# A change to a kernel

A Trainium2 kernel in raw Bass. Each change is traced through the code before it is run; then its result is given, and at the end why.

## The inputs

From the reference program:

~~~python
D_MODEL = 1024
BATCH = 1
SEQ = 1024
DEPTH = 1
DEC_BATCH = 8
DEC_SEQ = 4
PAST_LEN = 4096
PAGE_SIZE = 128
POOL_WINDOWS = (2, 4, 8, 16)
N_POOL_GROUPS = len(POOL_WINDOWS)
POOL_WIDTH = D_MODEL // 2
POOL_GROUP = POOL_WIDTH // N_POOL_GROUPS
POOL_HIST = max(POOL_WINDOWS) - 1
ATTN_GROUPS = ((128, 1), (512, 4), (2048, 16))
N_ATTN_GROUPS = len(ATTN_GROUPS)
HEAD_DIM = 64
HEADS_PER_GROUP = D_MODEL // 256
GROUP_WIDTH = HEADS_PER_GROUP * HEAD_DIM
ROPE_THETA = 10000.0
QB = 128
D_FF = 11 * D_MODEL // 4
CONV_W = 3
RMS_EPS = 1e-6
GATE_OFF = POOL_WIDTH + 3 * N_ATTN_GROUPS * GROUP_WIDTH
IN_WIDTH = GATE_OFF + 2 * D_MODEL
kernel_name = 'hybrid_pool_dilated_attn_convffn_step'
_drawn_inputs = setup_inputs
def setup_inputs(seed: int = 0) -> dict:
    key = jax.random.key(seed)
    ks = iter(jax.random.split(key, 32))
    def nrm(shape, scale):
        return scale * jax.random.normal(next(ks), shape, jnp.float32)
    wb = [min(w, PAST_LEN) for w, _ in ATTN_GROUPS]
    kvs = (DEPTH, DEC_BATCH)
    hd = (HEADS_PER_GROUP, HEAD_DIM)
    return {
        'x_prompt': nrm((BATCH, SEQ, D_MODEL), 1.0),
        'x_sample': nrm((DEC_BATCH, DEC_SEQ, D_MODEL), 1.0),
        'state_pool': nrm((DEPTH, DEC_BATCH, POOL_HIST, POOL_WIDTH), 1.0),
        'cache_k_w128': nrm(kvs + (wb[0],) + hd, 1.0),
        'cache_v_w128': nrm(kvs + (wb[0],) + hd, 1.0),
        'cache_k_w512': nrm(kvs + (wb[1],) + hd, 1.0),
        'cache_v_w512': nrm(kvs + (wb[1],) + hd, 1.0),
        'cache_k_w2048': nrm(kvs + (wb[2],) + hd, 1.0),
        'cache_v_w2048': nrm(kvs + (wb[2],) + hd, 1.0),
        'state_ffn_conv': nrm((DEPTH, DEC_BATCH, CONV_W - 1, 2 * D_FF), 1.0),
        'norm_mix_pre': 1.0 + nrm((DEPTH, D_MODEL), 0.05),
        'norm_mix_post': 1.0 + nrm((DEPTH, D_MODEL), 0.05),
        'norm_ffn_pre': 1.0 + nrm((DEPTH, D_MODEL), 0.05),
        'norm_ffn_post': 1.0 + nrm((DEPTH, D_MODEL), 0.05),
        'w_in': nrm((DEPTH, D_MODEL, IN_WIDTH), D_MODEL ** -0.5),
        'b_gate': nrm((DEPTH, 2 * D_MODEL), 0.1),
        'pool_w': nrm((DEPTH, N_POOL_GROUPS, POOL_GROUP, POOL_GROUP), POOL_GROUP ** -0.5),
        'pool_scale': 1.0 + nrm((DEPTH, POOL_WIDTH), 0.1),
        'w_branch_pool': nrm((DEPTH, POOL_WIDTH, D_MODEL), POOL_WIDTH ** -0.5),
        'w_branch_attn': nrm((DEPTH, GROUP_WIDTH, D_MODEL), GROUP_WIDTH ** -0.5),
        'w_out': nrm((DEPTH, D_MODEL, D_MODEL), D_MODEL ** -0.5),
        'ffn_w_up': nrm((DEPTH, D_MODEL, 2 * D_FF), D_MODEL ** -0.5),
        'ffn_conv_w': nrm((DEPTH, CONV_W, 2 * D_FF), CONV_W ** -0.5),
        'ffn_conv_b': nrm((DEPTH, 2 * D_FF), 0.02),
        'ffn_w_down': nrm((DEPTH, D_FF, D_MODEL), D_FF ** -0.5),
    }
def setup_inputs(seed=0):
    import zlib
    import numpy as np
    out = dict(_drawn_inputs(seed))
    spreads = {}
    factors = {'ffn_conv_b': 3.542}
    for name, (base, spread) in spreads.items():
        noise = np.random.default_rng([zlib.crc32(name.encode()), seed]).standard_normal(out[name].shape)
        drawn = base * np.exp(spread * noise) if base else spread * noise
        out[name] = __import__('jax').numpy.asarray(drawn.astype(out[name].dtype))
    for name, factor in factors.items():
        out[name] = (out[name] * factor).astype(out[name].dtype)
    return out
~~~

## The kernel

This version passes the check below. Parts that the changes do not touch are left out, as marked.

~~~python
from contextlib import ExitStack
import numpy as np
import concourse.bass as bass
from concourse import mybir
F32 = mybir.dt.float32
F32R = mybir.dt.float32r
ALU = mybir.AluOpType
ACT = mybir.ActivationFunctionType
AX_X = mybir.AxisListType.X
P = 128
D = 1024
KC = D // P
# ... lines 13 to 15 left out
T = TP + TS
# ... lines 17 to 27 left out
FC = F // P
FM, DQ = FC // 2, D // 2
# ... lines 30 to 70 left out
def build(nc, io):
    ctx = ExitStack()
    with ctx:
# ... lines 74 to 248 left out
        row_sum = sb("row_sum", [P, 4, DQ])
# ... lines 250 to 253 left out
        cact = [sb("cact0", [P, T])]
# ... lines 255 to 261 left out
        cact.append(sb("cact1", [P, T]))
# ... lines 263 to 271 left out
        def operand(offset, row, at_row):
            width = [P, at_row + 2, row]
            kinds = (("stage", F32), ("hi", F32R), ("lo", F32R))
            return [at(offset + 4 * 2 * row * i)(f"down_{kind}_{offset}", [P, 2, row], dt)[:, :, 0:DQ] for i, (kind, dt) in enumerate(kinds)]
        d_slots = [operand(offset, row, 0) for offset, row in ((Z, T), (Y, T), (HT + 8704, DQ), (HT + 20992, DQ), (TW, DQ), (TW + 24 * DQ, DQ))]
# ... lines 277 to 284 left out
        s_left = at(Z + 4 * HALF)("s_left", [TS, DQ])
# ... lines 286 to 306 left out
        asum = nc.dram_tensor("asum", (FM, P, 4, DQ), F32, kind="Internal").ap()
# ... lines 308 to 350 left out
        const_in = sem("const_in")
# ... lines 352 to 354 left out
        ident_in = sem("ident_in")
# ... lines 356 to 450 left out
        conv_done = [sem(f"conv_done{s}") for s in range(2)]
        gelu_done = sem("gelu_done")
        act_ready = sem("act_ready")
# ... lines 454 to 479 left out
        pair_step, row_step, row_out = par_turned, ident_in, const_in
        PAIR_STEP, ROW_STEP, ROW_OUT = 1, 16, 16 * 8
# ... lines 482 to 493 left out
        def _(sp):
# ... lines 495 to 717 left out
            def load_down(s):
                n, m = divmod(s, FM)
                even, odd = acts[2 * m * P:(2 * m + 1) * P, :], acts[(2 * m + 1) * P:(2 * m + 2) * P, :]
                rows, weights = ((even[:, 0:DQ], w_dn[2 * m][:, 0:DQ]), (odd[:, 0:DQ], w_dn[2 * m + 1][:, 0:DQ]),
                                 (asum[m, :, 1, :], wsum[m, :, 1, DQ:D]), (asum[m, :, 2, :], wsum[m, :, 0, DQ:D]),
                                 (asum[m, :, 0, :], wsum[m, :, 0, 0:DQ]), (asum[m, :, 3, :], w_dn[2 * m + 1][:, DQ:D]),
                                 (odd[:, DQ:TP], wsum[m, :, 1, 0:DQ]))[n]
# ... lines 725 to 728 left out
                elif n == 2:
                    sp.wait_ge(row_out, ROW_OUT + 16 * (m + 1))
# ... lines 731 to 754 left out
            for s in range(NWD, NDOWN):
# ... lines 756 to 761 left out
                if s == 2 * FM:
                    sp.wait_ge(row_step, ROW_STEP + 4 * FM)
# ... lines 764 to 781 left out
        def _(pool):
# ... lines 783 to 852 left out
                pool.wait_ge(sv_in[0], 16 * (b + 1))
                if b >= 1:
                    pool.wait_ge(c_done, b + 1)
                if b >= 2:
                    pool.wait_ge(s_lo, LO0 + b - 1)
                pool.tensor_tensor(acc[:, :, :].rearrange("p t (h d) -> p t h d", d=DH),
                                   vt[0][:, 0:1, :].rearrange("p t (h d) -> p t h d", d=DH).to_broadcast([P, NT, NH, DH]),
                                   weights(0).rearrange("p (t h) -> p t h", h=NH).unsqueeze(3).to_broadcast([P, NT, NH, DH]),
                                   ALU.mult).then_inc(s_pv, 1)
                for g in range(1, NG):
                    pool.wait_ge(sv_in[g], 16 * (b + 1))
                    v = vt[g][:, :, :].rearrange("p t (h d) -> p (t h) d", d=DH)
                    pool.tensor_tensor(v, v, weights(g).unsqueeze(2).to_broadcast([P, NT * NH, DH]), ALU.mult).then_inc(s_mul, 1)
                    pool.wait_ge(s_mul, MUL0 + 2 * b + g)
                    pool.wait_ge(s_pv, NG * (b + 1) + g)
                    pool.tensor_tensor(acc[:, :, :], acc[:, :, :], vt[g][:, :, :], ALU.add).then_inc(s_pv, 1)
            pool.memset(pick[:, :].bitcast(F32), 0.0).then_inc(pool_set, 1)
            pool.wait_ge(pool_set, 2)
            pool.memset(pick[:, NB:NB + 1].bitcast(F32), 1.0).then_inc(pool_set, 1)
            pool.wait_ge(s_oT, 1)
            pool.dma_start(ats, oacc[:, :]).then_inc(ats_out, 16)
            pool.wait_ge(s_pT_out, 1)
            for b in range(NB):
                cached_values(b)
            def sums(f):
                x11, x12, x21, x22 = (tw_stage[a][:, h * HK:(h + 1) * HK, :] for a in range(2) for h in range(2))
                pool.wait_ge(w_lo, f * 7 + (U0 - 1))
                pool.wait_ge(wq_in[1][0], f * 16 + (WQ0[1] + 16))
                pool.wait_ge(wq_in[1][1], f * 16 + (WQ0[1] + 16))
                pool.tensor_tensor(ws_sum[0][:, :, :], x21, x22, ALU.add).then_inc(w_sum, 1)
                pool.wait_ge(wq_in[0][0], f * 16 + (WQ0[0] + 16))
                pool.wait_ge(w_sum, f * 4 + (U0 + 1))
                pool.tensor_tensor(ws_sum[1][:, :, :], ws_sum[0][:, :, :], x11, ALU.subtract).then_inc(w_sum, 1)
                pool.tensor_tensor(ws_sum[2][:, :, :], x11, x21, ALU.subtract).then_inc(w_sum, 1)
                pool.wait_ge(w_lo, f * 7 + U0)
                pool.wait_ge(wq_in[0][1], f * 16 + (WQ0[0] + 16))
                pool.wait_ge(w_sum, f * 4 + (U0 + 2))
                pool.tensor_tensor(ws_sum[3][:, :, :], x12, ws_sum[1][:, :, :], ALU.subtract).then_inc(w_sum, 1)
            def second_half(i):
                n = ORDER[i]
                a, b = max(n * P - HALF, 0), n * P + tile_of(n)[1] - HALF
                pool.wait_ge(t_step, U0 + 2 * HALF_TILES.index(i) + 2)
                pool.tensor_tensor(t_sum[3][:, :, a:b], t_sum[2][:, :, a:b], h1[:, 0:HK, a:b], ALU.subtract)
                pool.tensor_tensor(t_sum[4][:, :, a:b], h1[:, HK:KC, a:b], t_sum[2][:, :, a:b], ALU.subtract).then_inc(t_sums, 1)
            def pair_sums(m):
                b = PAIR_BUF[m]
                w11, w12, w21, w22 = (w_pair[b][:, x, c * DQ:(c + 1) * DQ] for x in range(2) for c in range(2))
                pool.wait_ge(pair_in[b], PAIR_IN[b] + 32 * pairs_in(m))
                pool.tensor_tensor(w11, w12, w11, ALU.subtract).then_inc(pair_step, 1)
                pool.wait_ge(pair_step, PAIR_STEP + 4 * m + 1)
                pool.tensor_tensor(w12, w22, w12, ALU.subtract).then_inc(pair_step, 1)
                pool.wait_ge(pair_step, PAIR_STEP + 4 * m + 2)
                pool.tensor_tensor(w22, w22, w11, ALU.subtract).then_inc(pair_step, 1)
                pool.wait_ge(pair_step, PAIR_STEP + 4 * m + 3)
                pool.tensor_tensor(w21, w22, w21, ALU.subtract).then_inc(pair_step, 1)
                pool.wait_ge(pair_step, PAIR_STEP + 4 * m + 4)
                for x in range(2):
                    pool.dma_start(wsum[m, :, x, :], w_pair[b][:, x, :]).then_inc(pair_out[b], 16)
            for m in range(8):
                pair_sums(m)
            for i, tile in enumerate(HALF_TILES[:3]):
                pair_sums(8 + i)
                second_half(tile)
            pool.wait_ge(x2_out, 16 * 7 + U0)
            pool.wait_ge(hn_ready[1], 7)
            sums(0)
            pool.wait_ge(o_mm, 9 + 2)
            pool.memset(chist[:, :, :], 0.0).then_inc(pool_set, 1)
            cp = io["conv_p"][0, 0].rearrange("i (a f p) -> i f a p", a=2, p=P)
            cs = io["conv_s"][0].rearrange("b i (a f p) -> (b i) f a p", a=2, p=P)
            def store(i, x, more=True):
                f = i * 2 + x
                pool.wait_ge(act_ready, f + 1)
                pool.dma_start(acts[bass.ds(f * P, P), :], cact[x][:, :]).then_inc(act_out[x], 16)
                if more:
                    sums(f + 2)
                pool.wait_ge(cnat_done, f + 1)
                pool.dma_start(cp[:, bass.ds(f, 1)].rearrange("r o a p -> r (o a) p"), cnat[0:2, :, :]).then_inc(cnat_out, 16)
                pool.dma_start(cs[:, bass.ds(f, 1)].rearrange("r o a p -> r (o a) p"), cnat[2:2 + 2 * NB, :, :])\
                    .then_inc(cnat_out, 16)
# ... lines 933 to 946 stand in the diff
                for x in range(2):
                    store(i, x)
                row_sums(i)
            for x in range(2):
                store(FC // 2 - 1, x, False)
            row_sums(FC // 2 - 1)
        @block.tensor
        def _(pe):
            def credit(s, n):
                pe.nop().then_inc(s, n)
            for s in ht_turned:
                credit(s, 2)
            credit(s_pv, 3)
            credit(o_mm, 2)
            def turn_tile(u, tiles, n, s, bank):
                pe.wait_ge(hn_ready[u], n + 1)
                pe.wait_ge(ht_done[u], n + 1)
                for c in range(KC):
                    last = pe.transpose(PS[:, bank + c // 4, (c % 4) * P:(c % 4 + 1) * P],
                                        tiles[s][:, c * P:(c + 1) * P], ident[:, :])
                last.then_inc(ht_turned[u], 1)
            def sample_rows(bank, w_hi, w_lo, width, k):
                passes = (((2 * TS, smp[k // HK][:, k % HK, :], w_hi), (TS, smp[k // HK][:, k % HK, 0:TS], w_lo)))
                for i, (rows, x, w) in enumerate(passes if k < KC - 1 else passes[::-1]):
                    last = pe.matmul(PS[0:rows, bank, 0:width], x, w[:, k, :], start=(k == 0 and i == 0), stop=(k == KC - 1 and i == 1))
                return last
            def v_slot(g, n):
                bank = n % 2
                if n >= 2:
                    pe.wait_ge(v_ready, g * NU + n - 1)
                else:
                    need(pe, rope_done, g * NTILE - 1 + n)
                if g == 0:
                    pe.wait_ge(ht_done[0], n + 1 + 2)
                for k in range(KC):
                    if n == 0:
                        pe.wait_ge(qw_lo, g * 16 + k + 1)
                    if n == NU:
                        last = sample_rows(bank, wv_hi, wv_lo, GW, k)
                        continue
                    for i, (x, w) in enumerate(((hT_hi, wv_hi), (hT_hi, wv_lo), (hT_lo, wv_hi))):
                        last = pe.matmul(PS[:, bank, 0:GW], tokens(x, 0, n, k), w[:, k, :],
                                         start=(k == 0 and i == 0), stop=(k == KC - 1 and i == 2))
                last.then_inc(v_done, 1)
            def qk_slot(g, j):
                bank = (j + 1) % 2
                if j >= 2:
                    pe.wait_ge(rope_done, g * NTILE + j - 1)
                else:
                    pe.wait_ge(v_ready, g * NU + 8)
                    if j:
                        pe.wait_ge(s_step, 2 * g + 2)
                for k in range(KC):
                    if j == 0:
                        pe.wait_ge(qw_lo, g * 16 + 8 + k + 1)
                        last = sample_rows(bank, wqk_hi, wqk_lo, 2 * GW, k)
                        continue
                    for i, (x, w) in enumerate(((hT_hi, wqk_hi), (hT_hi, wqk_lo), (hT_lo, wqk_hi))):
                        last = pe.matmul(PS[:, bank, :], tokens(x, g, j - 1, k), w[:, k, :],
                                         start=(k == 0 and i == 0), stop=(k == KC - 1 and i == 2))
                last.then_inc(qk_done, 1)
            def turn_unit(g, u):
                n = g * NU + u
                pe.wait_ge(rope_done, g * NTILE + u + 2)
                need(pe, a_qkT, n)
                bank = 6 if g == 2 else 2
                if (g, u) == (2, 0):
                    pe.wait_ge(a_pT_hi, 2 * NU)
                for c in range(4):
                    last = pe.transpose(PS[:, bank, c * P:(c + 1) * P], zr[(u + 1) % 3][:, c * P:(c + 1) * P], ident[:, :])
                last.then_inc(a_turned, 1)
            def blocks_of(g, u):
                return [((u - 1) % 3, 0)] * has_prev(g, u) + [(u % 3, 1)]
            def score_unit(g, u):
                n = g * NU + u
                pe.wait_ge(a_qkT, n + 1)
                need(pe, a_max, n)
                for h in range(NH):
                    c, hh = divmod(h, 2)
                    half = slice(hh * DH, hh * DH + DH)
# ... lines 1027 to 1086 left out
            def channels(pair, s, kc, x_hi, x_lo, free, copied, between=None, first=None):
                bank = 3 * s if first is None else first
                pe.wait_ge(tw_lo_done, pair * 2 + (s + 1 + 2))
# ... lines 1090 to 1357 left out
        def _(act):
# ... lines 1359 to 1446 left out
            def split_tw(pair, s, kc):
                act.wait_ge(tw_in[s], pair * 16 + 16)
                act.wait_ge(tp_done[s], pair)
# ... lines 1450 to 1671 left out
            def conv_start(f, a):
                act.wait_ge(cedge, f + 1)
                act.wait_ge(c_out, f * 7 + (U0 + 7 - a))
                if a:
                    act.wait_ge(act_ready, f)
# ... lines 1677 to 1684 left out
            def gelu(f):
                act.wait_ge(conv_done[0], f + 1)
                act.wait_ge(act_ready, f)
# ... lines 1688 to 1752 left out
        def _(dve):
# ... lines 1754 to 1891 left out
            def low_tw(pair, s, kc):
                dve.wait_ge(tw_hi_done, pair * 2 + (s + 1))
# ... lines 1894 to 2159 left out
                    summed(0, 0, 2, 2)
                    summed(0, 0, 3, 3)
                renorm(i)
                if i:
                    out_turned(i - 1)
                if i == 7:
                    quarter(0, 0, 0, 0, 0)
                    quarter(0, 0, 0, 1, 1)
                    low_t(1, 2, 0)
                    low_t(2, 1, 0)
                    low_t(3, 3, 0)
            quarter(0, 0, 1, 1, 4)
            summed(0, 0, 1, 5)
            out_turned(8)
            second_half(7)
            second_half(8)
            dve.wait_ge(pool_set, 4)
            for a in range(2):
                dve.memset(cext[a][:, 0:2], 0.0)
            def samples(x, width):
                return x.rearrange("p (b t) -> p b t", t=width)
            def low_down(s):
                dve.wait_ge(wd_hi_done, s + 1)
                dve.tensor_tensor(d_lo[s % NWD], d_stage[s % NWD], d_hi[s % NWD].bitcast(F32), ALU.subtract).then_inc(wd_lo_done, 1)
            def low_samples(part):
                parts = ((0, FM - 1, FM), (1, 0, FM)) if part else ((0, 0, FM - 1),)
                for x, a, b in parts:
                    dve.tensor_tensor(s_both[:, x, a:b, TS:2 * TS], s_stage[:, x, a:b, :], s_both[:, x, a:b, 0:TS].bitcast(F32), ALU.subtract)
            def c11(f):
                dve.wait_ge(p_done, f * 7 + (U0 + 2))
                dve.wait_ge(u_out, f + (U0 + 1))
                dve.tensor_tensor(cext[0][:, 2:2 + HALF].rearrange("p (b t) -> p b t", b=2), PS[:, 0:2, 0:BH], p1[:, :, :],
                                  ALU.add).then_inc(c_out, 1)
            def with_p6(f):
                dve.wait_ge(p_done, f * 7 + (U0 + 3))
                dve.tensor_tensor(u2[:, :, :], PS[:, 4:6, 0:BH], p1[:, :, :], ALU.add).then_inc(c_out, 1)
            def with_p7(f):
                dve.wait_ge(p_done, f * 7 + (U0 + 4))
                dve.wait_ge(c_out, f * 7 + (U0 + 2))
                dve.tensor_tensor(u3[:, :, :], PS[:, 2:4, 0:BH], u2[:, :, :], ALU.add).then_inc(c_out, 1)
            def c21(f):
                dve.wait_ge(p_done, f * 7 + (U0 + 5))
                dve.wait_ge(c_out, f * 7 + (U0 + 3))
                dve.tensor_tensor(cext[1][:, 2:2 + HALF].rearrange("p (b t) -> p b t", b=2), PS[:, 0:2, 0:BH], u3[:, :, :],
                                  ALU.add).then_inc(c_out, 1)
            def right_half(a, bank, other, u):
                dve.tensor_tensor(cext[a][:, 2 + HALF:2 + HALF + BH], PS[:, bank, 0:BH], u[:, 0, :], ALU.add)
                dve.tensor_tensor(cext[a][:, 2 + HALF + BH:2 + TP], PS[:, other, 0:BH - TS], u[:, 1, 0:BH - TS], ALU.add)
                return dve.tensor_tensor(samples(cext[a][:, 2 + TP:CW_], 6)[:, :, 2:6], samples(PS[:, other, BH - TS:BH], NT),
                                         samples(u[:, 1, BH - TS:BH], NT), ALU.add)
            def c22(f, first=False):
                dve.wait_ge(p_done, f * 7 + (U0 + 6))
                if first:
                    dve.tensor_tensor(u2[:, 0, :], PS[:, 7, 0:BH], u2[:, 0, :], ALU.add)
                    dve.tensor_tensor(u2[:, 1, :], PS[:, 5, 0:BH], u2[:, 1, :], ALU.add).then_inc(c_out, 1)
                else:
                    dve.tensor_tensor(u2[:, :, :], PS[:, 4:6, 0:BH], u2[:, :, :], ALU.add).then_inc(c_out, 1)
                dve.wait_ge(ctail_done, f * 2)
                right_half(1, 7 if first else 4, 5, u3).then_inc(c_out, 1)
            def c12(f):
                dve.wait_ge(p_done, f * 7 + (U0 + 7))
                dve.wait_ge(c_out, f * 7 + (U0 + 5))
                right_half(0, 0, 1, u2).then_inc(c_out, 1)
            def edges(f):
                dve.wait_ge(chist_t, f + 1)
                for x in range(2):
                    edge = dve.tensor_copy(samples(cext[x][:, 2 + TP:CW_], 6)[:, :, 0:2],
                                           PS[:, 6, x * P:x * P + 2 * NB].rearrange("p (b t) -> p b t", t=2))
                edge.then_inc(cedge, 1)
            def near(f, a):
                dve.wait_ge(conv0[a], f + 1)
                dve.scalar_tensor_tensor(cacc[a][:, 2:CW_], cext[a][:, 1:CW_ - 1], taps[1][:, bass.ds(f + a * FC, 1)],
                                         cacc[a][:, 2:CW_], ALU.mult, ALU.add).then_inc(conv_step, 1)
            def far(f, a):
                dve.wait_ge(conv_step, f * 2 + (2 - a))
                dve.scalar_tensor_tensor(cacc[a][:, 2:CW_], cext[a][:, 0:CW_ - 2], taps[0][:, bass.ds(f + a * FC, 1)],
                                         cacc[a][:, 2:CW_], ALU.mult, ALU.add).then_inc(conv_done[a], 1)
            def gated_up(i, x):
                f = i * 2 + x
                dve.wait_ge(gelu_done, f + 1)
# ... lines 2240 to 2249 stand in the diff
                    c12(f - 1)
                    summed(f, r, 3, 3)
                    far(f - 1, 1)
                if first:
                    dve.wait_ge(t_sums, TS0 + 5)
                    low_t(5, 2, 1)
                    low_t(6, 3, 1)
                    c11(f)
                    low_t(4, 4, 0)
                    low_t(7, 4, 1)
                    with_p6(f)
                    low_t(8, 1, 1)
                    summed(f, r, 4, 6)
                    low_weights(7, 3, tw_stage[0][:, 0:HK, :])
                    edges(f)
                else:
                    quarter(f, r, 1, 1, 4)
                    near(f - 1, 0)
                    far(f - 1, 0)
                    summed(f, r, 1, 5)
                    dve.wait_ge(conv_done[0], f)
                    c11(f)
                    dve.wait_ge(conv_done[1], f)
                    edges(f)
                    with_p6(f)
                    summed(f, r, 4, 6)
                    gated_up(*pair)
                with_p7(f)
                if not last and not first:
                    low_weights(f * 7 + 7, (7 * r + 7) % 4, tw_stage[0][:, 0:HK, :])
                c21(f)
                if not last:
                    low_weights(f * 7 + 8, (7 * r + 8) % 4, tw_stage[0][:, HK:KC, :])
                else:
                    low_down(0)
# ... lines 2285 to 2290 stand in the diff
                for r in range(1, 5):
                    up(i * 4 + r, r % 4, pair=(i * 2 + (r - 1) // 2, (r - 1) % 2))
            up(FC - 1, (FC - 1) % 4, last=True, pair=(FC // 2 - 1, 0))
            low_down(1)
            c12(FC - 1)
            near(FC - 1, 1)
            low_down(2)
            far(FC - 1, 1)
            near(FC - 1, 0)
            dve.wait_ge(wd_hi_done, 4)
            low_samples(0)
            low_down(3)
# ... lines 2303 to 2308 stand in the diff
                c11, v, u3, c22 = left(t)
                ps = PS[:, bank_of(n, t), :]
                if n < 6 and t == 3:
                    dve.wait_ge(wd_used, (n + 1) * FM)
                else:
                    dve.wait_ge(f_mm, 3 * n + t + 1)
                if n == 0 and t == 0:
                    dve.wait_ge(row_step, ROW_STEP + 4 * FM)
                    for x in range(2):
                        dve.wait_ge(act_out[x], ACT_OUT + 16 * FM)
                if n:
                    dve.wait_ge(f_free, 4 * (n - 1) + t + 1)
                if n == 0:
                    last = dve.tensor_copy(v, ps)
                elif n == 1:
                    last = dve.tensor_tensor(c11, ps, v, ALU.add)
                elif n == 3:
                    last = dve.tensor_tensor(u3, ps, v, ALU.add)
                elif n == 6:
                    last = dve.tensor_tensor(u3, u3, ps, ALU.subtract)
                else:
                    if n == 4:
                        dve.tensor_tensor(c22, ps, u3, ALU.add)
                    last = dve.tensor_tensor(v, ps, v, ALU.add)
                last.then_inc(f_free, 1)
            s_steps = [U0 + 10]
            def s_part(ins):
                ins.then_inc(t_step, 1)
                s_steps[0] += 1
                dve.wait_ge(t_step, s_steps[0])
            def evict_samples(i):
                dst = (s_left[:, :], fsum[:, 0:DQ], fsum[:, DQ:D])[i]
                dve.wait_ge(wd_used, (1, 2, 6)[i] * FM)
                s_part(dve.tensor_copy(dst, PS[TS:2 * TS, 7, :]))
                s_part(dve.tensor_tensor(dst, PS[0:TS, 7, :], dst, ALU.add))
                dve.nop().then_inc(s_evac, 1)
                if i:
                    s_part(dve.tensor_tensor(dst, dst, s_left[:, :], ALU.add))
            f_steps = [0]
            def final_rows(i):
                n = DOWN_ORDER[i]
                rows = tile_of(n)[1]
                y = fsum[:, :] if n == 8 else y_tile[n][:, :]
                dve.wait_ge(o_ss, 9 + i + 1)
                if i == 0:
                    dve.wait_ge(gain_in, 64)
                dve.tensor_tensor(y, y, gfin[0:rows, :], ALU.mult).then_inc(f_step, 1)
                dve.wait_ge(o_rms, 9 + i + 1)
                dve.reciprocal(prstd[0:rows, 1, n:n + 1], prms[0:rows, 1, n:n + 1]).then_inc(f_step, 1)
                dve.wait_ge(f_step, 2 * i + 2)
                if n % 4 == 0:
                    dve.wait_ge(x_in[n // 4], 16 * (4 if n == 0 else 3))
                dve.scalar_tensor_tensor(y, y, prstd[0:rows, 1, n:n + 1], xnat[0:rows, n, :], ALU.mult, ALU.add).then_inc(y_ready, 1)
            for s in range(5, NDOWN):
                if s == FM - 1:
                    dve.wait_ge(wd_hi_done, s + 1)
                    low_samples(1)
                low_down(s)
                if s % FM == 3 and s > FM:
                    n = s // FM - 1
                    for t in range(4):
                        evict(n, t)
                    if n in (0, 1, 5):
                        evict_samples(min(n, 2))
                if s in (NDOWN - 8, NDOWN - 7, NDOWN - 5):
                    final_rows({NDOWN - 8: 0, NDOWN - 7: 1, NDOWN - 5: 2}[s])
            final_rows(3)
            final_rows(4)
            for t in range(4):
                evict(6, t)
                final_rows(5 + t)
_OUT = [("y_prompt", (1, TP, D)), ("y_sample", (NB, NT, D)), ("pool_p", (1, 1, HIST, PW)), ("pool_s", (1, NB, HIST, PW))]
for _w, _ in WINDOWS:
    for _n in "kv":
        _OUT += [(f"{_n}{_w}_p", (1, 1, min(_w, TP), NH, DH)), (f"{_n}{_w}_s", (1, NB, _w, NH, DH))]
_OUT += [("conv_p", (1, 1, 2, 2 * F)), ("conv_s", (1, NB, 2, 2 * F))]
def kernel(**inputs):
    import concourse.bacc as bacc
    from concourse.bass_utils import run_bass_kernel_spmd
    nc = bacc.Bacc("TRN2", target_bir_lowering=False, num_devices=1)
# ... lines 2389 to 2395 left out
~~~

## The check

Each version is built for the chip and then run in the instruction-level simulator with its race detector on. The run must end, and the outputs must be finite and agree with the reference within bounds. A version can fail by a data race, a semaphore race, a deadlock, NaN or inf, wrong values, a read of memory that it has not written, or a refusal by the build. The simulator fills memory that was never written with NaN and refuses most reads of bytes that still belong to an earlier tile.

## Change 1, to the kernel above

~~~diff
--- before.py
+++ after.py
@@ -933,14 +933,6 @@
             pool.wait_ge(t_lo_done, U0 + 7)
             sums(1)
             def row_sums(i):
-                a11, a21, a12, a22 = (cact[x][:, c * DQ:(c + 1) * DQ] for x in range(2) for c in range(2))
-                pool.wait_ge(row_out, i * 16 + ROW_OUT)
-                pool.tensor_tensor(row_sum[:, 0, :], a21, a22, ALU.add).then_inc(row_step, 1)
-                pool.tensor_tensor(row_sum[:, 2, :], a11, a21, ALU.subtract).then_inc(row_step, 1)
-                pool.wait_ge(row_step, i * 4 + (ROW_STEP + 1))
-                pool.tensor_tensor(row_sum[:, 1, :], row_sum[:, 0, :], a11, ALU.subtract).then_inc(row_step, 1)
-                pool.wait_ge(row_step, i * 4 + (ROW_STEP + 3))
-                pool.tensor_tensor(row_sum[:, 3, :], a12, row_sum[:, 1, :], ALU.subtract).then_inc(row_step, 1)
                 pool.wait_ge(row_step, i * 4 + (ROW_STEP + 4))
                 pool.dma_start(asum[bass.ds(i, 1)].rearrange("o p q c -> (o p) q c"), row_sum[:, :, :]).then_inc(row_out, 16)
             with pool.Fori(0, FC // 2 - 1) as i:
@@ -2240,10 +2232,19 @@
                 dve.wait_ge(conv_done[1], f + 1)
                 need = i * 16 + ACT_OUT
                 dve.wait_ge(act_out[x], need)
-                dve.wait_ge(row_step, i * 4 + ROW_STEP)
                 dve.tensor_tensor(cact[x][:, 0:TP], cgel[:, 2:2 + TP], cacc[1][:, 2:2 + TP], ALU.mult)
                 dve.tensor_tensor(samples(cact[x][:, TP:T], NT), samples(cgel[:, 2 + TP:CW_], 6)[:, :, 2:6],
                                   samples(cacc[1][:, 2 + TP:CW_], 6)[:, :, 2:6], ALU.mult).then_inc(act_ready, 1)
+            def row_sums(i):
+                a11, a21, a12, a22 = (cact[x][:, c * DQ:(c + 1) * DQ] for x in range(2) for c in range(2))
+                dve.wait_ge(act_ready, i * 2 + 2)
+                dve.wait_ge(row_out, i * 16 + ROW_OUT)
+                dve.tensor_tensor(row_sum[:, 0, :], a21, a22, ALU.add).then_inc(row_step, 1)
+                dve.tensor_tensor(row_sum[:, 2, :], a11, a21, ALU.subtract).then_inc(row_step, 1)
+                dve.wait_ge(row_step, i * 4 + (ROW_STEP + 1))
+                dve.tensor_tensor(row_sum[:, 1, :], row_sum[:, 0, :], a11, ALU.subtract).then_inc(row_step, 1)
+                dve.wait_ge(row_step, i * 4 + (ROW_STEP + 3))
+                dve.tensor_tensor(row_sum[:, 3, :], a12, row_sum[:, 1, :], ALU.subtract).then_inc(row_step, 1)
             def up(f, r, first=False, last=False, pair=None):
                 if not first:
                     near(f - 1, 1)
@@ -2285,6 +2286,8 @@
                 c22(f, first)
                 if not last:
                     low_weights(f * 7 + 9, (7 * r + 9) % 4, ws_sum[1][:, :, :])
+                if pair and pair[1]:
+                    row_sums(pair[0])
             up(0, 0, first=True)
             dve.wait_ge(x2_out, 16 * NTILE + U0)
             with dve.Fori(0, (FC - 2) // 4) as i:
@@ -2303,6 +2306,7 @@
             far(FC - 1, 0)
             gated_up(FC // 2 - 1, 1)
             low_down(4)
+            row_sums(FC // 2 - 1)
             def left(t):
                 return y_tile[t][:, 0:DQ], y_tile[t][:, DQ:D], y_tile[4 + t][:, 0:DQ], y_tile[4 + t][:, DQ:D]
             def evict(n, t):
~~~

### Trace

1. Hunks in order.
 - Pool `row_sums(i)`: the four `tensor_tensor` and their waits go. `pool.wait_ge(row_step, i * 4 + (ROW_STEP + 4))` and the DMA `row_sum` -> `asum` stay.
 - `gated_up`: loses `dve.wait_ge(row_step, i * 4 + ROW_STEP)`.
 - New DVE `row_sums(i)`: same four operations on `cact`, `row_sum`, `row_step`, plus waits on `act_ready` and `row_out`.
 - `up`: calls `row_sums(pair[0])` at its end when `pair[1]` is 1.
 - Tail: `row_sums(FC // 2 - 1)` after `low_down(4)`.

2. Coverage. `ffn` width is 2816, so FC = 22 and FM = 11. The DVE loop runs (22-2)//4 = 5 trips, r = 1..4, on f = 1..20, with `pair=(i * 2 + (r - 1) // 2, (r - 1) % 2)`. First trip: r=2 gives (0,1), r=4 gives (1,1). Trip i=2 gives pairs 4 and 5; trip i=4 gives 8 and 9. `up(0, 0, first=True)` has `pair=None`, and `if pair and pair[1]` stops there. `up(21)` has pair (10,0), so no call; the tail call supplies 10. That is 11 calls, 0..10, matching Pool's ten loop trips plus one. `pair[1]` is a Python integer, and `pair[0]` enters only wait values, as `gated_up` already uses it.

3. Counts on `row_step` (`ident_in`, base 16). For i=0 the operations reach 17, 18, 19, 20; Pool waits 20. For i=5: 37..40, Pool waits 40. For i=10: 57..60, Pool waits 60. SP and `evict` wait `ROW_STEP + 4 * FM` = 60. Could a wait be met by the wrong increment? Only DVE now increments past 16, and the Trainium skill's PSUM page says the VectorE queue is strict FIFO. The wait for 17 follows increments 17 and 18, and the first comes from the producer of `row_sum[:, 0, :]`. The wait for 19 can be met only once the third operation, which makes `row_sum[:, 1, :]`, has incremented. The last read is therefore safe.

4. `act_ready`: `gated_up` adds one per f, and DVE is its only visible incrementer. For pair i, f = 2i+1 brings it to 2i+2, exactly `dve.wait_ge(act_ready, i * 2 + 2)`. Values are 2, 12 and 22 for i = 0, 5, 10. This matters because the Trainium skill on VectorE says the drain alone does not make a same-engine read-after-write safe; the wait supplies it. The increment sits on the second (sample) multiply, but the first multiply of the same x is earlier in the FIFO, and x=0 is earlier still.

5. `row_sum` reuse. Can DVE overwrite rows still being stored? `dve.wait_ge(row_out, i * 16 + ROW_OUT)`: i=0 needs 128, the constants' count; i=1 needs 144, one full DMA; i=10 needs 288, ten. Only one `row_out` DMA can be in flight, because the next `row_step` values come after this wait. So no partial increments of two DMAs mix. Pool's DMA in turn waits for all four results. Both directions are ordered.

6. `cact` overwrite. With the `row_step` wait removed, can `gated_up(i+1, x)` overwrite halves that `row_sums(i)` still reads? Readers are now DVE and the `acts` DMA. The DMA is covered by `dve.wait_ge(act_out[x], need)`, kept. The DVE reads precede in the FIFO, and `gated_up` first waits `conv_done[1]` at f+1, incremented by `far(f, 1)`, issued by DVE after the earlier `row_sums`. That own-engine completion lies between. At the tail, `evict` waits `row_step` 60 before its first write, after the last read of a12. Closed.

7. Deadlock, loop. Take pair 0: DVE in `up(2)` runs `gated_up(0,1)`, bringing `act_ready` to 2, then `with_p7(2)`, `c21`, `c22(2)`, `low_weights(2*7+9, ..., ws_sum[1])`, then `row_sums(0)`. Pool runs `store(0,1)`: `act_ready` 2, the `acts` DMA, `sums(3)`, `cnat_done` 2, then its wait for 20. Does anything DVE needs before `row_sums(0)` lie behind Pool's wait? `low_weights(23)` is index 2 of f=3, so it needs `sums(3)`, which Pool issues in `store(0,1)`, before the wait. `sums(4)` lies in `store(1,0)`, behind it, but is gated by `act_ready` 3, which only `up(3)` makes. `c22(2)` needs `ctail_done` 4, the tails of f=0 and 1; stores of `cnat` for those are also in `store(0,0)` and `store(0,1)`. No cycle closes. A middle trip is the same shifted: `up(10)` needs `sums(11)`, issued by `store(4,1)`, since f = 9 and f+2 = 11.

8. The reverse direction: does `sums(3)` wait for something DVE does after its own `row_sums(0)`? It asks `w_lo` up to 21+U0. U0 is defined in left-out lines, but `low_weights(23)` already needed `sums(3)` within `up(2)` in this order, and no DVE instruction before that call moved. The added `row_out` wait for i asks only for the DMA of i-1, which Pool issues after DVE's `row_sums(i-1)`. For i=0 it is the base value. Closed.

9. Deadlock, tail. `row_sums(10)` follows `low_down(4)`, so it depends on `wd_hi_done` 5. Tiles s = 0..4 have n=0 in `load_down`: they read `acts` and `w_dn`, not `asum`. The printed `row_out` gate is for n == 2, s >= 22, and SP's `row_step` wait is at s == 22. Neither stands before s=4. The `row_out` wait of 288 for i=10 was filled by Pool's DMA of pair 9, after `up(20)`. Lines 725-728 and 756-761 are left out; nothing printed makes the early tiles depend on pair 10.

10. Lost transitive order. The old `row_step` chain told DVE and SP that Pool had passed its stores. DVE still gets Pool progress through `sums` and through `row_out`. At s == 22 SP formerly learned that Pool had issued the last `cact` DMA, never that it landed; `evict` separately waits `act_out`. For `asum` SP uses `row_out`, still posted by the same Pool DMA. First write of `row_sum`: its address neighbours are not all printed, but before `row_sums(0)` DVE depends on Pool's `sums(3)` through the data of `ws_sum[1]`, so Pool's earlier compute precedes it.

11. Operands. `cact` slices cover columns 0:512 and 512:1024 of T, within the row; `row_sum` slices are DQ wide. All are SBUF, all 128 partitions, starting at partition 0, so the different-quadrant hang on the Trainium skill's VectorE page does not apply. Nothing is allocated. Add and subtract are unchanged, and the formulas equal the removed ones. The shared port with GpSimd affects time only.

12. Weighing. The riskiest new access is DVE's rewrite of `row_sum` while Pool's DMA may read it; `dve.wait_ge(row_out, i * 16 + ROW_OUT)` closes it. The next risk, Pool stopping at 20+4i while DVE needs `ws_sum[1]`, closes because `sums(f + 2)` precedes that stop. What remains is aliasing or waits in left-out lines. The forecast is a pass.

Verdict before the run: it passes the check (chance of passing: 87 in 100).

### Result

The version passed the check. It also gave the right result on a Trainium2 chip.

## Why change 1 passed

A near version failed with a data race:

~~~text
RaceCondition: Single-core race (core 0)
READ(cact1_223) without proper synchronization with prior op WRITE(cact1_223) which is DVE instruction #1419, but this READ is only synchronized with DVE instructions through #1418.
Prior Instruction I-12898 : DVE TensorTensor wait:S[act_out1]>=224 out=[dt.float32@cact1_223_set:[[1056, 128], [1, 1024]]] in=[dt.float32@cgel_227_set+2:[[1074, 128], [1, 1024]], dt.float32@cacc1_226_set+2:[[1074, 128], [1, 1024]]] op=AluOpType.mult 
[cut]
~~~

From that version to this one:

~~~diff
--- before.py
+++ after.py
@@ -2238,4 +2238,5 @@
             def row_sums(i):
                 a11, a21, a12, a22 = (cact[x][:, c * DQ:(c + 1) * DQ] for x in range(2) for c in range(2))
+                dve.wait_ge(act_ready, i * 2 + 2)
                 dve.wait_ge(row_out, i * 16 + ROW_OUT)
                 dve.tensor_tensor(row_sum[:, 0, :], a21, a22, ALU.add).then_inc(row_step, 1)
@@ -2306,5 +2307,4 @@
             gated_up(FC // 2 - 1, 1)
             low_down(4)
-            dve.wait_ge(conv_done[0], FC)
             row_sums(FC // 2 - 1)
             def left(t):
~~~

The easiest place to break is the tail. There `gated_up(FC // 2 - 1, 1)` writes `cact[1]`, and `row_sums(FC // 2 - 1)` reads it on the same engine, with only `low_down(4)` between. In `row_sums`, `dve.wait_ge(act_ready, i * 2 + 2)` asks for 22 at i = 10. That count comes from the second multiply of this `gated_up`, behind the wide one in the queue, so both have finished.

The near version lacked that wait and had `dve.wait_ge(conv_done[0], FC)` instead. That is met by `far(FC - 1, 0)`, issued just before the `gated_up`, so it covers nothing later. The message fits: the write is #1419, a [1, 1024] multiply of `cgel` and `cacc1`, and the read is synchronised only through #1418, which is likely that `far`. The reader is not named; it is likely the first add of `row_sums`, `a21 + a22`, in the tail.

In the loop, `c21` already waits on `c_out` for `with_p7`, issued after `gated_up`, so those calls were likely covered without the new wait.

The rule is on the Trainium skill's VectorE page: the drain does not make a same-engine read-after-write safe. The message agrees. In the kernel before the change Pool did these reads, behind `pool.wait_ge(act_ready, f + 1)` in `store`.

The trace in hindsight. Step 4 decided it: it gave the `act_ready` values 2, 12 and 22 and named the same-engine read-after-write that the near version ran into. Step 12 ranked the rewrite of `row_sum` as the riskiest access, which step 5 had closed; the near run failed at the read of `cact` instead, also closed. Steps 8, 9 and 10 leaned on left-out lines (the value of U0, the early `load_down` waits, the address neighbours of `row_sum`). The pass settles those doubts for the simulator; the right result on a chip supports it there.

To carry over. When work moves onto the engine that produces its input, check that a wait on a semaphore raised by the producing write itself or by a later compute instruction of that engine, directly or through a count that another engine raises after waiting for it, or an explicit drain, stands between that write and the first read; a count raised by an earlier instruction of that queue does not cover it.
